# A change to a kernel

A Trainium2 kernel in Tile for eight cores. Each change is traced through the code before it is run; then its result is given, and at the end why.

## The inputs

From the reference program:

~~~python
D_MODEL = 1024
BATCH = 1
SEQ = 256
DEPTH = 2
CTX_LEN = 256
GRID_W = 64
N_HEADS = 8
HEAD_DIM = 64
ATT_W = N_HEADS * HEAD_DIM
WIN_ROWS = 8
WIN_COLS = 16
HY_W = 512
HY_ORDER = 2
HY_SHORT = 3
HY_EMB = 33
HY_BANDS = (HY_EMB - 1) // 2
HY_FILT = 64
HY_DECAY_TARGET = 1e-2
HY_FAST_PCT = 0.3
HY_SLOW_PCT = 1.5
HY_MAX_DECAY = math.log(HY_DECAY_TARGET) / HY_FAST_PCT
HY_MIN_DECAY = math.log(HY_DECAY_TARGET) / HY_SLOW_PCT
HY_DECAY_SHIFT = 0.05
PROJ_W = 3 * ATT_W + 3 * HY_W + 2 * D_MODEL
D_FF = 2816
N_EXPERTS = 8
TOP_K = 2
N_DENSE = (DEPTH + 1) // 2
N_MOE = DEPTH // 2
N_MOD = 6
EPS = 1e-6
kernel_name = "hybrid_na_hyena_moe_dit_block"
~~~

The reference program's inputs, by name, type and shape, before any split over the cores:

~~~text
x: bfloat16 [1, 256, 1024]
c: bfloat16 [1, 1024]
ctx: bfloat16 [1, 256, 1024]
c_ctx: bfloat16 [1024]
w_mod: bfloat16 [2, 1024, 6144]
b_mod: bfloat16 [2, 6144]
norm1_g: bfloat16 [2, 1024]
norm2_g: bfloat16 [2, 1024]
w_in: bfloat16 [2, 1024, 5120]
rpb: bfloat16 [2, 8, 15, 31]
hy_conv_w: bfloat16 [2, 3, 1536]
hy_conv_b: bfloat16 [2, 1536]
hy_w1: bfloat16 [2, 33, 64]
hy_b1: bfloat16 [2, 64]
hy_w2: bfloat16 [2, 64, 64]
hy_b2: bfloat16 [2, 64]
hy_w3: bfloat16 [2, 64, 1024]
hy_freq: bfloat16 [2, 2, 64]
hy_bias: bfloat16 [2, 2, 512]
w_pa: bfloat16 [2, 512, 1024]
w_pb: bfloat16 [2, 512, 1024]
w_o: bfloat16 [2, 1024, 1024]
ffn_w1: bfloat16 [1, 1024, 2816]
ffn_w3: bfloat16 [1, 1024, 2816]
ffn_w2: bfloat16 [1, 2816, 1024]
moe_router: bfloat16 [1, 1024, 8]
moe_w1: bfloat16 [1, 8, 1024, 2816]
moe_w3: bfloat16 [1, 8, 1024, 2816]
moe_w2: bfloat16 [1, 8, 2816, 1024]
final_g: bfloat16 [1024]
~~~

## The kernel

This version passes the check below. Parts that the changes do not touch are left out, as marked.

~~~python
import math
import numpy as np
import ml_dtypes
from concourse import mybir
import concourse.bass as bass
BF = mybir.dt.bfloat16
F32 = mybir.dt.float32
F16 = mybir.dt.float16
F32R = mybir.dt.float32r
ACT = mybir.ActivationFunctionType
ALU = mybir.AluOpType
AX = mybir.AxisListType
G8 = [list(range(8))]
EPS = 1e-6
C8 = ("core_a", "core_b", "hbm")
NEG = -1e30
FSET = {"fw1", "fw3", "fw2", "ysl", "ysc", "ogc", "mgc", "PTc", "cvb0c", "cvb1c", "cvb2c", "cvfc", "ztc",
        "ht1c", "ht2c", "hYc", "htfc", "hzc", "oc", "m1c", "m2c", "mc", "ft1l", "fs1l", "ft3l", "ft1c", "fs1c", "ft3c",
        "ffgl", "ffgc", "prc0", "prc1"}
def input_shard_spec():
    return {
        "c": (None, C8),
# ... lines 23 to 36 left out
def _bf(a):
    return np.ascontiguousarray(np.asarray(a, np.float32).astype(ml_dtypes.bfloat16))
def _h(a):
    return np.ascontiguousarray(np.asarray(a, np.float32).astype(np.float16))
def _f(a):
    return np.ascontiguousarray(np.asarray(a, np.float32))
# ... lines 43 to 51 left out
    pos = np.arange(256, dtype=np.float32)
# ... lines 53 to 58 left out
    win = np.exp(-dist[:, None] * rates[None, :]) + 0.05
    win = win.reshape(2, 128, 2, 8, 64).transpose(3, 1, 0, 2, 4).reshape(8, 128, 256)
# ... lines 61 to 65 left out
    ident = np.eye(128)
# ... lines 67 to 70 left out
def kernel(tc, ins, outs):
    from contextlib import ExitStack
    with ExitStack() as es:
        _body(tc, ins, outs, es)
def _body(tc, ins, outs, es):
    nc = tc.nc
    V, S, P, T = nc.vector, nc.scalar, nc.gpsimd, nc.tensor
    dma = nc.sync.dma_start
# ... lines 79 to 83 left out
    dpool = es.enter_context(tc.tile_pool(name="dr", bufs=1, space=bass.MemoryType.DRAM))
    pools = {}
    def mt(shape, dt=BF, name="t", tag=None, pool=None):
        tag = tag or name
        pool = pool or pools.get("F" if tag in FSET else None, pm)
        return pool.tile(shape, dt, name=name, tag=tag)
    def pt(name="mm", shape=(128, 512), dt=F32, bufs=5):
        return ps.tile(list(shape), dt, name=name, tag=name, bufs=bufs)
    def ptr(shape, dt=BF):
        return ps.tile(list(shape), dt, name="tr", tag="tr", bufs=3)
    epool_cm = tc.sbuf_pool(name="early", bufs=1)
    ep = epool_cm.__enter__()
    def et(shape, dt=BF, name="t"):
        return ep.tile(shape, dt, name=name, tag=name)
    adma = nc.scalar.dma_start
    PI = math.pi
    craw = et([128, 2], BF, "craw")
    dma(out=craw[:, 0:1], in_=ins["c"].rearrange("o p -> p o"))
    dma(out=craw[:, 1:2], in_=ins["c_ctx"].rearrange("(p o) -> p o", o=1))
    wmf = ins["w_mod"]
    def load_wm(i):
        t = ep.tile([128, 2048], BF, name=f"wm{i}", tag="wm", bufs=2)
        dma(out=t[:], in_=wmf[i // 3, :, (i % 3) * 2048:(i % 3 + 1) * 2048])
        return t
# ... lines 108 to 110 left out
    ident = blk[:, 0:128]
# ... lines 112 to 122 left out
        dma(out=xt[:, 2 * s:2 * s + 2, :], in_=ins[nm][0].rearrange("(t p) d -> p t d", p=128))
    dma(out=blh[:, 0:128], in_=dr["blh"][:, 0:128])
# ... lines 125 to 139 left out
    win = [et([128, 8, 640], BF, "win0"), mt([128, 8, 640], BF, "win1")]
    PIECES = [(0, 1536, 64), (64, 0, 64), (128, 2048, 64), (192, 512, 64), (256, 2560, 64), (320, 1024, 64),
              (384, 3072, 128), (512, 4096, 128)]
    def load_win(l):
        wv = ins["w_in"][l].rearrange("(k p) f -> p k f", p=128)
        for d0, s0, w in PIECES:
            dma(out=win[l][:, :, d0:d0 + w], in_=wv[:, :, bass.ds(pid * w + s0, w)])
    load_win(0)
    dma(out=blh[:, 128:896], in_=dr["blh"][:, 128:896])
    hw3b = et([128, 2, 64], BF, "hw3b")
    for l in range(2):
        dma(out=hw3b[l * 64:l * 64 + 64], in_=ins["hy_w3"][l].rearrange("k (o c) -> k o c", o=2)[:, :, bass.ds(pid * 64, 64)])
    cW = et([128, 2, 128], BF, "cW")
    dma(out=cW[:], in_=dr["cW"][bass.ds(pid, 1), :, :].rearrange("o p (t f) -> p (o t) f", t=2))
    hrow = et([28, 64], BF, "hrow")
    dma(out=hrow[0:18, :], in_=ins["hy_conv_w"].rearrange("l j (s c) -> (l j s) c", s=3)[:, bass.ds(pid * 64, 64)])
    dma(out=hrow[18:24, :], in_=ins["hy_conv_b"].rearrange("l (s c) -> (l s) c", s=3)[:, bass.ds(pid * 64, 64)])
    dma(out=hrow[24:28, :], in_=ins["hy_bias"].rearrange("l o c -> (l o) c")[:, bass.ds(pid * 64, 64)])
    rpd = dpool.tile([30, 64, 128], BF, name="rpd")
    dma(out=rpd[:, :, :], in_=rp[:].unsqueeze(1).to_broadcast([30, 64, 128]))
    cI = mt([96, 4, 256], F16, "cI")
    dma(out=cI[:], in_=dr["cI"][:, :].rearrange("p (q f) -> p q f", q=4))
    oh = mt([128, 8], F32, "oh")
    dma(out=oh[:], in_=dr["oh"][bass.ds(pid, 1), :, :].rearrange("o p e -> p (o e)"))
    xo = et([128, 4, 128], BF, "xo")
    for s, nm in enumerate(("x", "ctx")):
        dma(out=xo[:, 2 * s:2 * s + 2, :],
            in_=ins[nm][0].rearrange("(t p) d -> p t d", p=128)[:, :, bass.ds(pid * 128, 128)])
    bm = mt([128, 2, 2, 256], BF, "bm")
    def load_bm(l):
        for r in range(4):
            base = rpd[:, :, :]
            src = bass.AP(base.tensor, base.offset + (l * 15 + 7 - r) * 8192 + 63, [[127, 64], [8192, 4], [1, 64]])
            p0 = (r % 2) * 64
            dma(out=bm[p0:p0 + 64, l, r // 2, :].rearrange("p (i k) -> p i k", i=4), in_=src)
    load_bm(0)
    wpab = [None, None]
    wo = [None, None]
    def load_merge(l):
        wpab[l] = mt([128, 8, 128], BF, "wpab")
        wo[l] = mt([128, 8, 128], BF, "wo")
        dma(out=wpab[l][0:64], in_=ins["w_pb"][l].rearrange("(r c) f -> c r f", c=64))
        dma(out=wpab[l][64:128], in_=ins["w_pa"][l].rearrange("(r c) f -> c r f", c=64))
        dma(out=wo[l][:], in_=ins["w_o"][l].rearrange("(k p) f -> p k f", p=128))
    FT = [(0, 128), (128, 128), (256, 96)]
    def allgather(dst, src, pat="R p f -> S p R f", stream=None):
        with tc.collective(replica_groups=G8, shared_outs=[dst], sems=1, stream=stream) as cc:
            (recv,) = cc.sems
            inc = cc.remote_dma_broadcast_einops(dst, src, remote_sem=recv, repeat=pat)
            cc.wait_inc(recv, inc, acquire=[dst])
    def alltoall(dst, src, pat="R p S f -> S p R f", stream=None):
        with tc.collective(replica_groups=G8, shared_outs=[dst], sems=1, stream=stream) as cc:
            (recv,) = cc.sems
            inc = cc.remote_dma_broadcast_einops(dst, src, remote_sem=recv, rearrange=pat)
            cc.wait_inc(recv, inc, acquire=[dst])
    def tt(e, out, a, b, op):
        return e.tensor_tensor(out=out, in0=a, in1=b, op=op)
    def ts(e, out, a, s1, op0, s2=None, op1=None):
        if op1 is None:
            return e.tensor_scalar(out=out, in0=a, scalar1=s1, scalar2=None, op0=op0)
        return e.tensor_scalar(out=out, in0=a, scalar1=s1, scalar2=s2, op0=op0, op1=op1)
    def stt(out, a, sc, b, op0, op1):
        return V.scalar_tensor_tensor(out=out, in0=a, scalar=sc, in1=b, op0=op0, op1=op1)
    mhalf = mt([128, 1], F32, "mhalf")
    V.memset(mhalf[:], -0.5)
    def rpow(out, a):
        return P.tensor_tensor(out=out, in0=a, in1=mhalf[:].to_broadcast(list(a.shape)), op=ALU.pow)
    M, A, SUB = ALU.mult, ALU.add, ALU.subtract
    def act(out, in_, f, **kw):
        return S.activation(out, in_, f, **kw)
    onesq = mt([128, 128], BF, "onesq")
    V.memset(onesq[:], 1.0)
    ones16 = mt([128, 16], BF, "ones16")
    V.memset(ones16[:], 1.0 / 16384.0)
    identf = mt([128, 128], F32, "identf")
    onesr = mt([128, 128], F32R, "onesr")
    V.tensor_copy(onesr[:], onesq[:])
    PEE = mybir.EngineType.PE
    cs = mt([128, 2], F16, "cs")
    act(cs[:], craw[:], ACT.Silu)
    mp = pt()
    for j in range(16):
        T.matmul(mp[:, 2 * j:2 * j + 2], lhsT=wm0[:, j * 128:(j + 1) * 128], rhs=cs[:], start=True, stop=True)
    ms0 = et([128, 32], F32, "ms0")
    V.tensor_copy(ms0[:], mp[:, 0:32])
    mg0 = et([128, 8, 32], F32, "mg0")
    allgather(mg0[:], ms0[:])
    V.tensor_copy(identf[:], ident)
    trp = ptr([128, 128])
    T.transpose(trp[:], rows[:], ident)
    bT = mt([128, 128], F32, "bT")
    V.tensor_copy(bT[:], trp[:])
    h1 = et([128, 8, 512], F16, "h1")
    ss = mt([128, 4], F32, "ss")
    xn = et([128, 4, 1024], F16, "xn")
    scr = win[1][:].rearrange("p k f -> p (k f)")
    junk, junkv = scr[:, 0:1024], scr[:, 1024:2048]
    rs = mt([128, 4], F32, "rs")
    for s in (1, 0):
        q0, q1 = 2 * s, 2 * s + 1
        act(junk, xt[:, q0, :], ACT.Square, accum_out=ss[:, q0:q0 + 1])
        V.scalar_tensor_tensor(out=junkv, in0=xt[:, q1, :], scalar=1.0, in1=xt[:, q1, :], op0=M, op1=M,
                               accum_out=ss[:, q1:q1 + 1])
        c2 = slice(2 * s, 2 * s + 2)
        ts(V, rs[:, c2], ss[:, c2], 1.0 / 1024, M, EPS, A)
        rpow(rs[:, c2], rs[:, c2])
        for q in (q0, q1):
            ts(V, xn[:, q, :], xt[:, q, :], rs[:, q:q + 1], M)
    hfp = ptr([128, 4])
    T.transpose(hfp[:], hfrow[:], ident[0:4, 0:4])
    hf = mt([128, 4], F32, "hf")
    V.tensor_copy(hf[:], hfp[:])
    fb = mt([128, 2], F32, "fb")
    tt(V, fb[:], hf[:, 0:2], hf[:, 2:4], M)
    hw1 = et([33, 128], F32, "hw1")
    V.tensor_copy(hw1[:], hw1b[:].rearrange("k l f -> k (l f)"))
    hw2 = et([128, 128], F32, "hw2")
    V.tensor_copy(hw2[:], hw2b[:])
    def sine(dst, psrc, o):
        arg = et([128, 256], F32, "sarg")
        ts(V, arg[:], psrc, hf[:, 2 + o:3 + o], M, fb[:, o:o + 1], A)
        kk = et([128, 256], F32, "skk")
        ts(V, kk[:], arg[:], 1.0 / (2 * PI), M, 12582912.0, A)
        ts(V, kk[:], kk[:], 12582912.0, SUB, -2 * PI, M)
        tt(V, arg[:], arg[:], kk[:], A)
        ts(V, arg[:], arg[:], 3.1415925, ALU.min, -3.1415925, ALU.max)
        act(dst, arg[:], ACT.Sin)
# ... lines 267 to 276 left out
    V.tensor_reduce(out=red0[:], in_=mg0[:].rearrange("p r c -> p c r"), axis=AX.X, op=A)
# ... lines 278 to 301 left out
    HA = mt([96, 2, 2, 4, 64], F16, "HA")
    HB = mt([96, 2, 2, 4, 64], F16, "HB")
    def filters():
# ... lines 305 to 313 left out
        for l in range(2):
            p4 = pt()
            for q in range(4):
                for t2 in range(2):
                    T.matmul(p4[0:96, q * 128:(q + 1) * 128], lhsT=cF[:, t2, q * 96:(q + 1) * 96], rhs=hw[:, l, t2, :],
                             start=(t2 == 0), stop=(t2 == 1))
            pv = p4[0:96, :].rearrange("p (q o c) -> p o q c", q=4, o=2)
            for d in range(2):
                act(HA[:, l, :, 2 * d:2 * d + 2, :], pv[:, :, 0:2, :], ACT.Copy, scale=1.0 / 16)
            act(HB[:, l, :, 2:4, :], pv[:, :, 2:4, :], ACT.Copy, scale=1.0 / 16)
            act(HB[:, l, :, 0:2, :], pv[:, :, 2:4, :], ACT.Copy, scale=-1.0 / 16)
    def mask_bias(l):
        for qt in range(2):
            tt(V, bm[:, l, qt, :].rearrange("p (i k) -> p i k", i=4),
               bm[:, l, qt, :].rearrange("p (i k) -> p i k", i=4),
               cmask.unsqueeze(1).to_broadcast([128, 4, 64]), ALU.min)
    xres = [mt([128, 256], F32, "xr0"), mt([128, 256], F32, "xr1")]
    def own_x():
        for s in range(2):
            tp = ptr([128, 256])
            for q in range(2):
                T.transpose(tp[:, q * 128:(q + 1) * 128], xo[:, 2 * s + q, :], ident)
            act(xres[s][:], tp[:], ACT.Copy)
    ms1 = et([128, 160], F32, "ms1")
    mg1 = et([128, 8, 160], F32, "mg1")
    red1 = et([128, 160], F32, "red1")
    def mods_rest():
        mp2 = pt()
        n = 0
        for i in range(1, 6):
            w = load_wm(i)
            for j in range(16):
                T.matmul(mp2[:, 2 * n:2 * n + 2], lhsT=w[:, j * 128:(j + 1) * 128], rhs=cs[:], start=True, stop=True)
                n += 1
        V.tensor_copy(ms1[:], mp2[:, 0:160])
        allgather(mg1[:], ms1[:])
        V.tensor_reduce(out=red1[:], in_=mg1[:].rearrange("p r c -> p c r"), axis=AX.X, op=A)
        tt(V, Mod[:].rearrange("p l j s -> p (l j) s")[:, 16:96, :], red1[:].rearrange("p (j s) -> p j s", s=2),
           bT[:, 16:96].unsqueeze(2).to_broadcast([128, 80, 2]), A)
    def scale_q(l):
        ts(P, win[l][:, :, 64:128], win[l][:, :, 64:128], 0.125, M)
    def cw(l, j, s):
        i = (l * 3 + j) * 3 + s
        return hc[:, i:i + 1]
    def cb(l, s):
        return hc[:, 18 + 3 * l + s:19 + 3 * l + s]
    def hbias(l, o):
        return hc[:, 24 + 2 * l + o:25 + 2 * l + o]
    NAMES = ("l", "c")
    def proj(l, s, rhs, rstd, bias, full=True):
        n = NAMES[s]
        u = []
        for m in range(3):
            pp = pt()
            ut = mt([128, 256], F16, f"u{m}{n}")
            if full:
                for k in range(8):
                    T.matmul(pp[:, 0:256], lhsT=win[l][:, k, m * 128:(m + 1) * 128], rhs=rhs(k),
                             start=(k == 0), stop=(k == 7))
                sl = slice(0, 128)
            else:
                if m == 0:
                    u.append(None)
                    continue
                for k in range(8):
                    T.matmul(pp[64:128, 0:256], lhsT=win[l][:, k, m * 128 + 64:(m + 1) * 128], rhs=rhs(k),
                             start=(k == 0), stop=(k == 7))
                sl = slice(64, 128)
            if rstd is None:
                act(ut[sl, :], pp[sl, 0:256], ACT.Copy)
            else:
                tmp = mt([128, 256], F16, f"utmp{n}")
                tt(V, tmp[sl, :], pp[sl, 0:256], rstd[sl, :], M)
                ts(V, ut[sl, :], tmp[sl, :], bias[sl, m, s:s + 1], A)
            u.append(ut)
        g = []
        if full:
            for m in (3, 4):
                pp = pt()
                for k in range(8):
                    T.matmul(pp[:, 0:256], lhsT=win[l][:, k, m * 128:(m + 1) * 128], rhs=rhs(k),
                             start=(k == 0), stop=(k == 7))
                gt = mt([128, 256], F16, f"g{m}{n}")
                if rstd is None:
                    act(gt[:], pp[:, 0:256], ACT.Tanh, scale=0.5)
                else:
                    tmp = mt([128, 256], F32, f"gtmp{n}")
                    tt(V, tmp[:], pp[:, 0:256], rstd[:], M)
                    act(gt[:], tmp[:], ACT.Tanh, scale=0.5, bias=bias[:, m, s:s + 1])
                ts(V, gt[:], gt[:], 1.0, A, (1.0 / 32, 2.0)[m - 3], M)
                g.append(gt)
        return u, g
    def vtok(u2, s):
        n = NAMES[s]
        tp = ptr([128, 2, 64], F16)
        for q in range(2):
            T.transpose(tp[:, q, :], u2[64:128, q * 128:(q + 1) * 128], identh[64:128, 64:128])
        vt = mt([128, 2, 64], F16, f"vt{n}")
        act(vt[:], tp[:], ACT.Copy)
        return vt
    def attention(l, s, u, kv, o):
        n = NAMES[s]
        nk = len(kv)
        PT = mt([128, 2 * nk, 256], F16, f"PT{n}")
# ... lines 418 to 444 left out
    def hyena(l, s, u, o):
# ... lines 446 to 457 left out
        for od in range(2):
# ... lines 459 to 471 left out
            Y = mt([96, 4, 64], F16, f"hY{n}")
            tt(V, t1[:], up[0:96, 0:256], HA[:, l, od].rearrange("p q c -> p (q c)"), M)
            tt(V, t2_[:], up[0:96, 128:384], HB[:, l, od].rearrange("p q c -> p (q c)"), M)
            tt(V, Y[:].rearrange("p q c -> p (q c)"), t1[:], t2_[:], A)
            yp = pt()
            for q in range(4):
# ... lines 478 to 480 left out
            if od == 0:
                z2 = mt([64, 256], F16, f"hz{n}")
                tt(V, z2[:], tf[:], cv[1][:], M)
                zin = z2
            else:
                tt(V, o[0:64, :], tf[:], cv[2][:], M)
    def merge(l, s, o, g, gate):
        n = NAMES[s]
        og = mt([128, 8, 256], F16, f"og{n}")
        allgather(og[:], o[:], stream=n)
        pb, pa = pt(), pt()
        for r in range(8):
            T.matmul(pb[:, 0:256], lhsT=wpab[l][0:64, r, :], rhs=og[0:64, r, :], start=(r == 0), stop=(r == 7))
            T.matmul(pa[:, 0:256], lhsT=wpab[l][64:128, r, :], rhs=og[64:128, r, :], start=(r == 0), stop=(r == 7))
        m1 = mt([128, 256], F32, f"m1{n}")
        m2 = mt([128, 256], F32, f"m2{n}")
        m = mt([128, 256], F16, f"m{n}")
        tt(V, m1[:], g[0][:], pa[:, 0:256], M)
        tt(V, m2[:], g[1][:], pb[:, 0:256], M)
        tt(V, m[:], m1[:], m2[:], A)
        mg = mt([128, 8, 256], F16, f"mg{n}")
        allgather(mg[:], m[:], stream=n)
        pw = pt()
        for k in range(8):
            T.matmul(pw[:, 0:256], lhsT=wo[l][:, k, :], rhs=mg[:, k, :], start=(k == 0), stop=(k == 7))
        stt(xres[s][:], pw[:, 0:256], gate, xres[s][:], M, A)
    def send_x(s, scale):
        n = NAMES[s]
        xa = mt([128, 256], BF, f"xa{n}")
        ts(V, xa[:], xres[s][:], scale, M)
        sq = mt([128, 256], BF, f"sq{n}")
        act(sq[:], xres[s][:], ACT.Square)
        xg = mt([128, 8, 256], BF, f"xg{n}")
        allgather(xg[:], xa[:], stream=n)
        sp = pt()
        T.matmul(sp[0:16, 0:256], lhsT=ones16[:], rhs=sq[:], start=True, stop=True)
        sr = mt([16, 256], BF, f"sr{n}")
        V.tensor_copy(sr[:], sp[0:16, 0:256])
        sg = mt([128, 256], BF, f"sg{n}")
        allgather(sg[:], sr[:], pat="R p f -> S (R p) f", stream=n)
        rp_ = pt()
        for q in range(2):
            T.matmul(rp_[:, q:q + 1], lhsT=sg[:, q * 128:(q + 1) * 128], rhs=onesq[:, 0:1], start=True, stop=True)
        r2 = mt([128, 2], F32, f"r2{n}")
        ts(V, r2[:], rp_[:, 0:2], EPS, A)
        rpow(r2[:], r2[:])
        dgr = mt([128, 2, 128], F32R, f"dgr{n}", tag="dgr")
        for q in range(2):
            ts(V, dgr[:, q, :], identf[:], r2[:, q:q + 1], M)
        rb = pt()
        T.matmul(rb[:, 0:256], lhsT=onesr[:], rhs=dgr[:].rearrange("p q t -> p (q t)"), start=True, stop=True)
        rstd = mt([128, 256], F32, f"rstd{n}")
        act(rstd[:], rb[:, 0:256], ACT.Copy)
        return xg, rstd
    def ffn0(s, xg, rstd, bias):
        n = NAMES[s]
        gt = mt([128, 3, 256], BF, f"ffg{n}")
        for i, (o, w) in enumerate(FT):
            p1, p3 = pt(), pt()
            for k in range(8):
                T.matmul(p1[0:w, 0:256], lhsT=fw1[:, k, o:o + w], rhs=xg[:, k, :], start=(k == 0), stop=(k == 7))
            for k in range(8):
                T.matmul(p3[0:w, 0:256], lhsT=fw3[:, k, o:o + w], rhs=xg[:, k, :], start=(k == 0), stop=(k == 7))
            t1 = mt([128, 256], F32, f"ft1{n}")
            s1 = mt([128, 256], F32, f"fs1{n}")
            t3 = mt([128, 256], F32, f"ft3{n}")
            tt(V, t1[0:w, :], p1[0:w, 0:256], rstd[0:w, :], M)
            act(s1[0:w, :], t1[0:w, :], ACT.Silu, bias=bias[0:w, i, s:s + 1])
            tt(V, t3[0:w, :], p3[0:w, 0:256], rstd[0:w, :], M)
            stt(gt[0:w, i, :], t3[0:w, :], bias[0:w, 3 + i, s:s + 1], s1[0:w, :], A, M)
        ys = mt([128, 8, 256], BF, f"ys{n}")
        for d2 in range(4):
            pp = pt()
            for h in range(2):
                dk = 2 * d2 + h
                for i, (o, w) in enumerate(FT):
                    T.matmul(pp[:, h * 256:(h + 1) * 256], lhsT=fw2[0:w, i, dk * 128:(dk + 1) * 128],
                             rhs=gt[0:w, i, :], start=(i == 0), stop=(i == 2))
            dst = ys[:, 2 * d2:2 * d2 + 2, :].rearrange("p a b -> p (a b)")
            if d2 % 2 == 0:
                act(dst, pp[:], ACT.Copy)
            else:
                V.tensor_copy(dst, pp[:])
        yr = mt([128, 8, 256], BF, f"og{n}")
        alltoall(yr[:], ys[:], stream=n)
        pp = pt()
        for r in range(8):
            T.matmul(pp[:, 0:256], lhsT=ident, rhs=yr[:, r, :], start=(r == 0), stop=(r == 7))
        stt(xres[s][:], pp[:, 0:256], own(0, 5, s), xres[s][:], M, A)
    ownM = mt([128, 2, 6, 2], F32, "ownM")
    ownG = mt([128, 32 // 8, 1], F32, "ownG")
    def own(l, m, s):
        return ownM[:, l, m, s:s + 1]
    def bias_cols(w, cols, shift, name):
        bp = pt()
        for i, (wt, o, wd) in enumerate(cols):
            for k in range(8):
                T.matmul(bp[0:wd, 2 * i:2 * i + 2], lhsT=wt[:, k, o:o + wd], rhs=shift[:, k, :],
                         start=(k == 0), stop=(k == 7))
        b = mt([128, len(cols), 2], F32, name)
        nn = len(cols)
        V.memset(b[:], 0.0)
        for i, (wt, o, wd) in enumerate(cols):
            V.tensor_copy(b[0:wd, i, :], bp[0:wd, 2 * i:2 * i + 2])
        return b
    scale_q(0)
    hs = lambda s: (lambda k: h1[:, k, s * 256:(s + 1) * 256])
    uc, gc = proj(0, 1, hs(1), None, None)
    ul, gl = proj(0, 0, hs(0), None, None)
# ... lines 590 to 598 left out
    dma(out=rt[:], in_=ins["moe_router"][0])
    tmpo = et([128, 24, 8], F32, "tmpo")
    tt(V, tmpo[:].rearrange("p (a s) e -> p a s e", s=2),
       Mod[:].rearrange("p l (m k) s -> p (l m) s k", k=8),
       oh[:].unsqueeze(1).unsqueeze(1).to_broadcast([128, 12, 2, 8]), M)
    V.tensor_reduce(out=ownM[:].rearrange("p l m s -> p (l m s)"), in_=tmpo[:], axis=AX.X, op=A)
    tt(V, tmpo[:, 0:4, :], bT[:, 96:128].rearrange("p (a e) -> p a e", e=8),
       oh[:].unsqueeze(1).to_broadcast([128, 4, 8]), M)
    V.tensor_reduce(out=ownG[:].rearrange("p a o -> p (a o)"), in_=tmpo[:, 0:4, :], axis=AX.X, op=A)
    oA = mt([128, 3, 2], F32, "oA")
    for i, (l, m, gi) in enumerate(((0, 4, 2), (1, 1, 1), (1, 4, 3))):
        ts(V, oA[:, i, :], ownM[:, l, m, :], 1.0, A, ownG[:, gi, :], M)
    hg = mt([128, 2, 2], F32, "hg")
    for l in range(2):
        ts(V, hg[:, l, :], ownM[:, l, 2, :], 16.0, M)
    sh20 = mt([128, 8, 2], F16, "sh20")
    V.tensor_copy(sh20[:], Mod[:, 0, 24:32, :])
# ... lines 616 to 619 left out
    pools["F"] = fpool_cm.__enter__()
    fw1 = mt([128, 8, 352], BF, "fw1")
    fw3 = mt([128, 8, 352], BF, "fw3")
    fw2 = mt([128, 3, 1024], BF, "fw2")
    dma(out=fw1[:], in_=ins["ffn_w1"][0].rearrange("(k p) f -> p k f", p=128))
    dma(out=fw3[:], in_=ins["ffn_w3"][0].rearrange("(k p) f -> p k f", p=128))
    for i, (o, n) in enumerate(FT):
        dma(out=fw2[0:n, i, :], in_=ins["ffn_w2"][0, o:o + n, :])
    mw1 = mt([128, 8, 2816], BF, "mw1")
    mw3a = mt([128, 4, 2816], BF, "mw3a")
    w1v = ins["moe_w1"][0, 0].rearrange("(k p) f -> p k f", p=128)
    w3v = ins["moe_w3"][0, 0].rearrange("(k p) f -> p k f", p=128)
    for k in range(8):
        dma(out=mw1[:, k, :], in_=w1v[:, k, :])
    for k in range(4):
        dma(out=mw3a[:, k, :], in_=w3v[:, k, :])
    vc = vtok(uc[2], 1)
    vl = vtok(ul[2], 0)
    ol = mt([128, 256], F16, "ol")
    oc = mt([128, 256], F16, "oc")
    attention(0, 0, ul, [(ul[1], vl), (uc[1], vc)], ol)
    hyena(0, 0, ul, ol)
    attention(0, 1, uc, [(uc[1], vc)], oc)
    hyena(0, 1, uc, oc)
    bf0 = bias_cols(None, [(fw1, o, w) for o, w in FT] + [(fw3, o, w) for o, w in FT], sh20, "bf0")
    merge(0, 0, ol, gl, hg[:, 0, 0:1])
    merge(0, 1, oc, gc, hg[:, 0, 1:2])
    xs = [send_x(0, oA[:, 0, 0:1]), send_x(1, oA[:, 0, 1:2])]
    scale_q(1)
    for s in (0, 1):
        ffn0(s, xs[s][0], xs[s][1], bf0)
    load_merge(1)
    fpool_cm.__exit__(None, None, None)
    del pools["F"]
    lp = es.enter_context(tc.sbuf_pool(name="late", bufs=1, reuse_waits="tile"))
    mw3b = lp.tile([128, 4, 2816], BF, name="mw3b")
    for k in range(4):
        dma(out=mw3b[:, k, :], in_=w3v[:, 4 + k, :])
    mw2 = lp.tile([128, 22, 1024], BF, name="mw2")
    w2v = ins["moe_w2"][0, 0].rearrange("(k p) f -> p k f", p=128)
    for k in range(0, 22, 2):
        dma(out=mw2[:, k:k + 2, :], in_=w2v[:, k:k + 2, :])
    bp1 = bias_cols(None, [(win[1], m * 128, 128) for m in range(5)], sh11, "bp1")
    ts(V, bp1[:, 3:5, :], bp1[:, 3:5, :], 0.5, M)
    xs = [send_x(0, oA[:, 1, 0:1]), send_x(1, oA[:, 1, 1:2])]
    uc, _ = proj(1, 1, lambda k: xs[1][0][:, k, :], xs[1][1], bp1, full=False)
    ul, gl = proj(1, 0, lambda k: xs[0][0][:, k, :], xs[0][1], bp1)
    vc = vtok(uc[2], 1)
    vl = vtok(ul[2], 0)
    ol = mt([128, 256], F16, "ol")
    attention(1, 0, ul, [(ul[1], vl), (uc[1], vc)], ol)
    hyena(1, 0, ul, ol)
    merge(1, 0, ol, gl, hg[:, 1, 0:1])
    x3 = xres[0]
    sh2 = mt([128, 8], F32, "sh2")
    V.tensor_copy(sh2[:], Mod[:, 1, 24:32, 0])
    shb = mt([128, 128], BF, "shb")
    ts(V, shb[:], onesq[:], own(1, 3, 0), M)
    xa = mt([128, 256], BF, "xal")
    ts(V, xa[:], x3[:], oA[:, 2, 0:1], M)
    sq = mt([128, 256], BF, "sql")
    act(sq[:], x3[:], ACT.Square)
    rpp = pt()
    for q in range(2):
        T.matmul(rpp[:, q * 9:q * 9 + 8], lhsT=xa[:, q * 128:(q + 1) * 128], rhs=rt[:], start=True, stop=True)
        T.matmul(rpp[:, q * 9 + 8:q * 9 + 9], lhsT=sq[:, q * 128:(q + 1) * 128], rhs=onesq[:, 0:1], start=True, stop=True)
    T.matmul(rpp[:, 18:26], lhsT=shb[:], rhs=rt[:], start=True, stop=True)
    rl = mt([128, 26], F32, "rl")
    V.tensor_copy(rl[:], rpp[:, 0:26])
    rg = mt([128, 8, 26], F32, "rg")
    allgather(rg[:], rl[:], stream="l")
    tp = ptr([128, 2, 128])
    for q in range(2):
        T.transpose(tp[:, q, :], xa[:, q * 128:(q + 1) * 128], ident)
    xtk = mt([128, 256], BF, "xtk", tag="u0l")
    act(xtk[:], tp[:].rearrange("p a b -> p (a b)"), ACT.Copy)
    xtg = mt([128, 8, 2, 128], BF, "xgl")
    allgather(xtg[:].rearrange("p r a b -> p r (a b)"), xtk[:], stream="l")
    rr = mt([128, 26], F32, "rr")
    V.tensor_reduce(out=rr[:], in_=rg[:].rearrange("p r c -> p c r"), axis=AX.X, op=A)
    rstd = mt([128, 2], F32, "rst2")
    ssv = rr[:, 0:18].rearrange("p (t c) -> p t c", t=2)
    ts(V, rstd[:], ssv[:, :, 8], 1.0 / 1024, M, EPS, A)
    rpow(rstd[:], rstd[:])
    lg = mt([128, 2, 8], F32, "lg")
    m8 = mt([128, 2, 8], F32, "m8")
    lo = mt([128, 2], F32, "lo")
    l8 = mt([128, 2, 8], F32, "l8")
    for q in range(2):
        stt(lg[:, q, :], ssv[:, q, 0:8], rstd[:, q:q + 1], rr[:, 18:26], M, A)
        V.max(m8[:, q, :], lg[:, q, :])
    tt(V, l8[:], lg[:], oh[:].unsqueeze(1).to_broadcast([128, 2, 8]), M)
    V.tensor_reduce(out=lo[:], in_=l8[:], axis=AX.X, op=A)
    msk = mt([128, 2], F32, "msk")
    tt(V, msk[:], lo[:], m8[:, :, 1], ALU.is_ge)
    mskb = mt([128, 2], BF, "mskb")
    V.tensor_copy(mskb[:], msk[:])
    dd = mt([128, 2], F32, "dd")
    tt(V, dd[:], m8[:, :, 0], m8[:, :, 1], A)
    stt(dd[:], lo[:], 2.0, dd[:], M, SUB)
    gw = mt([128, 2], F32, "gw")
    act(gw[:], dd[:], ACT.Tanh, scale=0.5)
    ts(V, gw[:], gw[:], 0.5, M, 0.5, A)
    tt(V, gw[:], gw[:], msk[:], M)
    rm = mt([128, 2], F32, "rm")
    tt(V, rm[:], rstd[:], msk[:], M)
    cp = pt()
    T.matmul(cp[:, 0:1], lhsT=tri, rhs=mskb[:, 0:1], start=True, stop=True)
    T.matmul(cp[:, 1:2], lhsT=onesq[:], rhs=mskb[:, 0:1], start=True, stop=False)
    T.matmul(cp[:, 1:2], lhsT=tri, rhs=mskb[:, 1:2], start=False, stop=True)
    pos = mt([128, 2], F32, "pos")
    V.tensor_copy(pos[:], cp[:, 0:2])
    io = mt([128, 256], F32, "io", tag="dgr")
    P.iota(io[:], pattern=[[1, 256]], base=1, channel_multiplier=0, allow_small_or_imprecise_dtypes=True)
    Pg = mt([128, 2, 256], BF, "Pg", tag="rstdl")
    Pw = mt([128, 2, 256], BF, "Pw", tag="m1l")
    for q in range(2):
        ts(V, Pg[:, q, :], io[:], pos[:, q:q + 1], ALU.is_equal, rm[:, q:q + 1], M)
        ts(V, Pw[:, q, :], io[:], pos[:, q:q + 1], ALU.is_equal, gw[:, q:q + 1], M)
    NB = 2
    CB = 128
    hgT = mt([128, 8, CB], BF, "hgT", tag="PTl")
    sgt = mt([128, 4, CB], F32, "sgt", tag="wpab")
    gff = mt([128, 22, CB], BF, "gff", tag="win1")
    PwT = mt([128, NB, 256], BF, "PwT", tag="m2l")
    yg = mt([128, NB, 1024], BF, "yg", tag="mgl")
    for b in range(NB):
        bs = slice(b * CB, (b + 1) * CB)
        tp = ptr([128, 256])
        for q in range(2):
            T.transpose(tp[:, q * 128:(q + 1) * 128], Pw[:, q, bs], ident)
        act(PwT[:, b, :], tp[:], ACT.Copy)
        for k4 in range(2):
            pp = pt()
            for kk in range(4):
                k = 4 * k4 + kk
                for q in range(2):
                    T.matmul(pp[:, kk * CB:(kk + 1) * CB], lhsT=xtg[:, k, q, :], rhs=Pg[:, q, bs],
                             start=(q == 0), stop=(q == 1))
            tt(V, hgT[:, 4 * k4:4 * k4 + 4, :], pp[:].rearrange("p (k c) -> p k c", k=4),
               sh2[:, 4 * k4:4 * k4 + 4].unsqueeze(2).to_broadcast([128, 4, CB]), A)
        for f0 in range(0, 22, 4):
            nf = min(4, 22 - f0)
            p1, p3 = pt(), pt()
            for wi, pp in ((0, p1), (1, p3)):
                for fi in range(nf):
                    f = f0 + fi
                    for k in range(8):
                        wt = mw1[:, k] if wi == 0 else (mw3a[:, k] if k < 4 else mw3b[:, k - 4])
                        T.matmul(pp[:, fi * CB:(fi + 1) * CB], lhsT=wt[:, f * 128:(f + 1) * 128],
                                 rhs=hgT[:, k, :], start=(k == 0), stop=(k == 7))
            sv = sgt[:, 0:nf, :].rearrange("p a b -> p (a b)")
            act(sv, p1[:, 0:nf * CB], ACT.Silu)
            tt(V, gff[:, f0:f0 + nf, :].rearrange("p a b -> p (a b)"), sv, p3[:, 0:nf * CB], M)
        for h in range(2):
            pp = pt()
            for f in range(22):
                T.matmul(pp[:], lhsT=gff[:, f, :], rhs=mw2[:, f, h * 512:(h + 1) * 512], start=(f == 0), stop=(f == 21))
            act(yg[:, b, h * 512:(h + 1) * 512], pp[:], ACT.Copy)
    yt = mt([128, 8, 2, 128], BF, "ytm", tag="xgl")
    for q in range(2):
        for h in range(2):
            pp = pt()
            for b in range(NB):
                T.matmul(pp[:], lhsT=PwT[:, b, q * 128:(q + 1) * 128], rhs=yg[:, b, h * 512:(h + 1) * 512],
                         start=(b == 0), stop=(b == NB - 1))
            V.tensor_copy(yt[:, 4 * h:4 * h + 4, q, :], pp[:].rearrange("p (a b) -> p a b", a=4))
    yr = mt([128, 8, 256], BF, "ogl")
    alltoall(yr[:], yt[:].rearrange("p r a b -> p r (a b)"), stream="l")
    xp = pt()
    for q in range(2):
        T.transpose(xp[:, q * 128:(q + 1) * 128], x3[:, q * 128:(q + 1) * 128], identf[:])
    x3t = mt([128, 256], F32, "x3t", tag="gtmpl")
    act(x3t[:], xp[:, 0:256], ACT.Copy)
    dg = mt([128, 128], BF, "dg")
    dgl = mt([128, 128], F32, "dgl", tag="cvb2l")
    onesf = mt([128, 128], F32, "onesf", tag="cvb1l")
    V.memset(onesf[:], 1.0)
    ts(V, dgl[:], identf[:], own(1, 5, 0), M)
    gp = pt()
    T.matmul(gp[:, 0:128], lhsT=onesf[:], rhs=dgl[:], start=True, stop=True)
    grow = mt([128, 128], F32, "grow", tag="ht1l")
    act(grow[:], gp[:, 0:128], ACT.Copy)
    yp = pt()
    for r in range(8):
        T.matmul(yp[:, 0:256], lhsT=ident, rhs=yr[:, r, :], start=(r == 0), stop=(r == 7))
    yv = mt([128, 2, 128], F32, "yv", tag="cvfl")
    tt(V, yv[:], yp[:, 0:256].rearrange("p (a b) -> p a b", a=2), grow[:].unsqueeze(1).to_broadcast([128, 2, 128]), M)
    x4 = mt([128, 256], BF, "x4", tag="u1l")
    tt(V, x4[:], yv[:].rearrange("p a b -> p (a b)"), x3t[:], A)
    xf = mt([128, 8, 2, 128], BF, "xf", tag="mgl")
    allgather(xf[:].rearrange("p r a b -> p r (a b)"), x4[:], stream="l")
    gf = mt([128, 1024], BF, "gf", tag="HA")
    fg = ins["final_g"]
    dma(out=gf[:], in_=fg.rearrange("(o d) -> o d", o=1).to_broadcast([128, 1024]))
    fin = mt([128, 2, 1024], BF, "fin", tag="xgc")
    fss = mt([128, 2], F32, "fss")
    junk2 = mt([128, 1024], BF, "junk2", tag="bm")
    for q in range(2):
        act(junk2[:].rearrange("p (r d) -> p r d", r=8), xf[:, :, q, :], ACT.Square, accum_out=fss[:, q:q + 1])
    ts(V, fss[:], fss[:], 1.0 / 1024, M, EPS, A)
    rpow(fss[:], fss[:])
    ov = outs[0][0].rearrange("(t p) d -> p t d", p=128)
# ... lines 823 to 825 left out
        dma(out=ov[:, q, :], in_=fin[:, q, :])
~~~

## The check

Each version is built for the chip and then run in the instruction-level simulator with its race detector on. The run must end, and the outputs must be finite and agree with the reference within bounds. A version can fail by a data race, a semaphore race, a deadlock, NaN or inf, wrong values, a read of memory that it has not written, or a refusal by the build. The simulator fills memory that was never written with NaN and refuses most reads of bytes that still belong to an earlier tile. Tile gives a tile its slot at its first write; tiles of one tag take their slots in the order in which the code first writes them, while other ready work may be reordered; a deadlock over slots is found when the kernel is built. The race detector takes semaphore waits and drains, with what follows from them, as order. Queue order serves between TensorE's matmuls and transposes, except in the row-tile case below; on another engine it does not order a compute instruction's write after an earlier compute instruction's read, whatever the distance. It also counts as data races, when nothing orders them, two engines on one PSUM bank and 32-partition quadrant, reads included; two matmuls from different row tiles of one tiling mode into one bank and quadrant; and two Pool instructions in which different Q7 cores both read or both write the same 16 partitions, the cores being counted from each operand's start partition. A wait on an engine's compute instruction covers its earlier compute instructions. Most reads of SBUF or PSUM bytes last written under another tensor's name are refused, padding included.

## Change 1, to the kernel above

~~~diff
--- before.py
+++ after.py
@@ -182,11 +182,22 @@
         dma(out=wpab[l][64:128], in_=ins["w_pa"][l].rearrange("(r c) f -> c r f", c=64))
         dma(out=wo[l][:], in_=ins["w_o"][l].rearrange("(k p) f -> p k f", p=128))
     FT = [(0, 128), (128, 128), (256, 96)]
+    wq, wdone = [], []
+    info = mybir.DependencyInfo(mybir.DependencyClass.Sync, mybir.DependencyReason.DATA)
+    def wflush(n, gate):
+        for i in range(min(n, len(wq))):
+            d, src = wq.pop(0)
+            ins_ = dma(out=d, in_=src)
+            if len(wdone) > 1:
+                tc.add_manual_dep(ins_.ins, wdone[-2].ins.name, info, reason="weight queue")
+            if i < 2 and gate is not None:
+                tc.add_manual_dep(ins_.ins, gate.ins.name, info, reason="weight gate")
+            wdone.append(ins_)
     def allgather(dst, src, pat="R p f -> S p R f", stream=None):
         with tc.collective(replica_groups=G8, shared_outs=[dst], sems=1, stream=stream) as cc:
             (recv,) = cc.sems
             inc = cc.remote_dma_broadcast_einops(dst, src, remote_sem=recv, repeat=pat)
-            cc.wait_inc(recv, inc, acquire=[dst])
+            return cc.wait_inc(recv, inc, acquire=[dst])
     def alltoall(dst, src, pat="R p S f -> S p R f", stream=None):
         with tc.collective(replica_groups=G8, shared_outs=[dst], sems=1, stream=stream) as cc:
             (recv,) = cc.sems
@@ -209,8 +220,6 @@
         return S.activation(out, in_, f, **kw)
     onesq = mt([128, 128], BF, "onesq")
     V.memset(onesq[:], 1.0)
-    ones16 = mt([128, 16], BF, "ones16")
-    V.memset(ones16[:], 1.0 / 16384.0)
     identf = mt([128, 128], F32, "identf")
     onesr = mt([128, 128], F32R, "onesr")
     V.tensor_copy(onesr[:], onesq[:])
@@ -360,7 +369,7 @@
     def hbias(l, o):
         return hc[:, 24 + 2 * l + o:25 + 2 * l + o]
     NAMES = ("l", "c")
-    def proj(l, s, rhs, rstd, bias, full=True):
+    def proj(l, s, rhs, rstd, bias, full=True, gate=None):
         n = NAMES[s]
         u = []
         for m in range(3):
@@ -368,8 +377,10 @@
             ut = mt([128, 256], F16, f"u{m}{n}")
             if full:
                 for k in range(8):
-                    T.matmul(pp[:, 0:256], lhsT=win[l][:, k, m * 128:(m + 1) * 128], rhs=rhs(k),
-                             start=(k == 0), stop=(k == 7))
+                    mm = T.matmul(pp[:, 0:256], lhsT=win[l][:, k, m * 128:(m + 1) * 128], rhs=rhs(k),
+                                  start=(k == 0), stop=(k == 7))
+                if m == 0 and gate:
+                    gate(mm)
                 sl = slice(0, 128)
             else:
                 if m == 0:
@@ -506,23 +517,19 @@
         stt(xres[s][:], pw[:, 0:256], gate, xres[s][:], M, A)
     def send_x(s, scale):
         n = NAMES[s]
-        xa = mt([128, 256], BF, f"xa{n}")
-        ts(V, xa[:], xres[s][:], scale, M)
+        xa = mt([128, 260], BF, f"xa{n}")
         sq = mt([128, 256], BF, f"sq{n}")
         act(sq[:], xres[s][:], ACT.Square)
-        xg = mt([128, 8, 256], BF, f"xg{n}")
-        allgather(xg[:], xa[:], stream=n)
+        ts(V, xa[:, 0:256], xres[s][:], scale, M)
         sp = pt()
-        T.matmul(sp[0:16, 0:256], lhsT=ones16[:], rhs=sq[:], start=True, stop=True)
-        sr = mt([16, 256], BF, f"sr{n}")
-        V.tensor_copy(sr[:], sp[0:16, 0:256])
-        sg = mt([128, 256], BF, f"sg{n}")
-        allgather(sg[:], sr[:], pat="R p f -> S (R p) f", stream=n)
-        rp_ = pt()
         for q in range(2):
-            T.matmul(rp_[:, q:q + 1], lhsT=sg[:, q * 128:(q + 1) * 128], rhs=onesq[:, 0:1], start=True, stop=True)
+            T.matmul(sp[:, q:q + 1], lhsT=sq[:, q * 128:(q + 1) * 128], rhs=onesq[:, 0:1], start=True, stop=True)
+        V.tensor_copy(xa[:, 256:260].bitcast(F32), sp[:, 0:2])
+        xg = mt([128, 8, 260], BF, f"xg{n}")
+        wi = allgather(xg[:], xa[:], stream=n)
         r2 = mt([128, 2], F32, f"r2{n}")
-        ts(V, r2[:], rp_[:, 0:2], EPS, A)
+        V.tensor_reduce(out=r2[:], in_=xg[:, :, 256:260].bitcast(F32).rearrange("p r c -> p c r"), axis=AX.X, op=A)
+        ts(V, r2[:], r2[:], 1.0 / 1024, M, EPS, A)
         rpow(r2[:], r2[:])
         dgr = mt([128, 2, 128], F32R, f"dgr{n}", tag="dgr")
         for q in range(2):
@@ -531,16 +538,18 @@
         T.matmul(rb[:, 0:256], lhsT=onesr[:], rhs=dgr[:].rearrange("p q t -> p (q t)"), start=True, stop=True)
         rstd = mt([128, 256], F32, f"rstd{n}")
         act(rstd[:], rb[:, 0:256], ACT.Copy)
-        return xg, rstd
+        return xg[:, :, 0:256], rstd
     def ffn0(s, xg, rstd, bias):
         n = NAMES[s]
         gt = mt([128, 3, 256], BF, f"ffg{n}")
         for i, (o, w) in enumerate(FT):
             p1, p3 = pt(), pt()
             for k in range(8):
-                T.matmul(p1[0:w, 0:256], lhsT=fw1[:, k, o:o + w], rhs=xg[:, k, :], start=(k == 0), stop=(k == 7))
+                mm = T.matmul(p1[0:w, 0:256], lhsT=fw1[:, k, o:o + w], rhs=xg[:, k, :], start=(k == 0), stop=(k == 7))
             for k in range(8):
                 T.matmul(p3[0:w, 0:256], lhsT=fw3[:, k, o:o + w], rhs=xg[:, k, :], start=(k == 0), stop=(k == 7))
+            if s == 1 and i == 0:
+                wflush(12, mm)
             t1 = mt([128, 256], F32, f"ft1{n}")
             s1 = mt([128, 256], F32, f"fs1{n}")
             t3 = mt([128, 256], F32, f"ft3{n}")
@@ -629,10 +638,14 @@
     mw3a = mt([128, 4, 2816], BF, "mw3a")
     w1v = ins["moe_w1"][0, 0].rearrange("(k p) f -> p k f", p=128)
     w3v = ins["moe_w3"][0, 0].rearrange("(k p) f -> p k f", p=128)
+    HF = 1408
     for k in range(8):
-        dma(out=mw1[:, k, :], in_=w1v[:, k, :])
+        for h in range(2):
+            wq.append((mw1[:, k, h * HF:(h + 1) * HF], w1v[:, k, h * HF:(h + 1) * HF]))
     for k in range(4):
-        dma(out=mw3a[:, k, :], in_=w3v[:, k, :])
+        for h in range(2):
+            wq.append((mw3a[:, k, h * HF:(h + 1) * HF], w3v[:, k, h * HF:(h + 1) * HF]))
+    wflush(8, None)
     vc = vtok(uc[2], 1)
     vl = vtok(ul[2], 0)
     ol = mt([128, 256], F16, "ol")
@@ -654,16 +667,17 @@
     lp = es.enter_context(tc.sbuf_pool(name="late", bufs=1, reuse_waits="tile"))
     mw3b = lp.tile([128, 4, 2816], BF, name="mw3b")
     for k in range(4):
-        dma(out=mw3b[:, k, :], in_=w3v[:, 4 + k, :])
+        for h in range(2):
+            wq.append((mw3b[:, k, h * HF:(h + 1) * HF], w3v[:, 4 + k, h * HF:(h + 1) * HF]))
     mw2 = lp.tile([128, 22, 1024], BF, name="mw2")
     w2v = ins["moe_w2"][0, 0].rearrange("(k p) f -> p k f", p=128)
-    for k in range(0, 22, 2):
-        dma(out=mw2[:, k:k + 2, :], in_=w2v[:, k:k + 2, :])
+    for k in range(22):
+        wq.append((mw2[:, k, :], w2v[:, k, :]))
     bp1 = bias_cols(None, [(win[1], m * 128, 128) for m in range(5)], sh11, "bp1")
     ts(V, bp1[:, 3:5, :], bp1[:, 3:5, :], 0.5, M)
     xs = [send_x(0, oA[:, 1, 0:1]), send_x(1, oA[:, 1, 1:2])]
     uc, _ = proj(1, 1, lambda k: xs[1][0][:, k, :], xs[1][1], bp1, full=False)
-    ul, gl = proj(1, 0, lambda k: xs[0][0][:, k, :], xs[0][1], bp1)
+    ul, gl = proj(1, 0, lambda k: xs[0][0][:, k, :], xs[0][1], bp1, gate=lambda mm: wflush(20, mm))
     vc = vtok(uc[2], 1)
     vl = vtok(ul[2], 0)
     ol = mt([128, 256], F16, "ol")
@@ -727,8 +741,12 @@
     T.matmul(cp[:, 0:1], lhsT=tri, rhs=mskb[:, 0:1], start=True, stop=True)
     T.matmul(cp[:, 1:2], lhsT=onesq[:], rhs=mskb[:, 0:1], start=True, stop=False)
     T.matmul(cp[:, 1:2], lhsT=tri, rhs=mskb[:, 1:2], start=False, stop=True)
-    pos = mt([128, 2], F32, "pos")
-    V.tensor_copy(pos[:], cp[:, 0:2])
+    for q in range(2):
+        T.matmul(cp[:, 2:3], lhsT=onesq[:], rhs=mskb[:, q:q + 1], start=(q == 0), stop=(q == 1))
+    pos = mt([128, 3], F32, "pos")
+    V.tensor_copy(pos[:], cp[:, 0:3])
+    cnti = mt([1, 1], mybir.dt.int32, "cnti")
+    V.tensor_copy(cnti[:], pos[0:1, 2:3])
     io = mt([128, 256], F32, "io", tag="dgr")
     P.iota(io[:], pattern=[[1, 256]], base=1, channel_multiplier=0, allow_small_or_imprecise_dtypes=True)
     Pg = mt([128, 2, 256], BF, "Pg", tag="rstdl")
@@ -736,28 +754,27 @@
     for q in range(2):
         ts(V, Pg[:, q, :], io[:], pos[:, q:q + 1], ALU.is_equal, rm[:, q:q + 1], M)
         ts(V, Pw[:, q, :], io[:], pos[:, q:q + 1], ALU.is_equal, gw[:, q:q + 1], M)
-    NB = 2
-    CB = 128
-    hgT = mt([128, 8, CB], BF, "hgT", tag="PTl")
-    sgt = mt([128, 4, CB], F32, "sgt", tag="wpab")
-    gff = mt([128, 22, CB], BF, "gff", tag="win1")
-    PwT = mt([128, NB, 256], BF, "PwT", tag="m2l")
-    yg = mt([128, NB, 1024], BF, "yg", tag="mgl")
-    for b in range(NB):
-        bs = slice(b * CB, (b + 1) * CB)
+    hgT = mt([128, 8, 128], BF, "hgT", tag="PTl")
+    sgt = mt([128, 4, 128], F32, "sgt", tag="wpab")
+    gff = mt([128, 22, 128], BF, "gff", tag="win1")
+    PwT = mt([128, 256], BF, "PwT", tag="m2l")
+    yg = mt([128, 1024], BF, "yg", tag="mgl")
+    yt = mt([128, 8, 2, 128], BF, "ytm", tag="ogl")
+    def expert(lo, cb, first):
+        bs = slice(lo, lo + cb)
+        for k4 in range(2):
+            pp = pt()
+            pv = pp[:, 0:4 * cb].rearrange("p (k c) -> p k c", k=4)
+            for kk in range(4):
+                for q in range(2):
+                    T.matmul(pv[:, kk, :], lhsT=xtg[:, 4 * k4 + kk, q, :], rhs=Pg[:, q, bs],
+                             start=(q == 0), stop=(q == 1))
+            tt(V, hgT[:, 4 * k4:4 * k4 + 4, 0:cb], pv,
+               sh2[:, 4 * k4:4 * k4 + 4].unsqueeze(2).to_broadcast([128, 4, cb]), A)
         tp = ptr([128, 256])
         for q in range(2):
-            T.transpose(tp[:, q * 128:(q + 1) * 128], Pw[:, q, bs], ident)
-        act(PwT[:, b, :], tp[:], ACT.Copy)
-        for k4 in range(2):
-            pp = pt()
-            for kk in range(4):
-                k = 4 * k4 + kk
-                for q in range(2):
-                    T.matmul(pp[:, kk * CB:(kk + 1) * CB], lhsT=xtg[:, k, q, :], rhs=Pg[:, q, bs],
-                             start=(q == 0), stop=(q == 1))
-            tt(V, hgT[:, 4 * k4:4 * k4 + 4, :], pp[:].rearrange("p (k c) -> p k c", k=4),
-               sh2[:, 4 * k4:4 * k4 + 4].unsqueeze(2).to_broadcast([128, 4, CB]), A)
+            T.transpose(tp[0:cb, q * 128:(q + 1) * 128], Pw[:, q, bs], ident)
+        act(PwT[0:cb, :], tp[0:cb, :], ACT.Copy)
         for f0 in range(0, 22, 4):
             nf = min(4, 22 - f0)
             p1, p3 = pt(), pt()
@@ -766,25 +783,39 @@
                     f = f0 + fi
                     for k in range(8):
                         wt = mw1[:, k] if wi == 0 else (mw3a[:, k] if k < 4 else mw3b[:, k - 4])
-                        T.matmul(pp[:, fi * CB:(fi + 1) * CB], lhsT=wt[:, f * 128:(f + 1) * 128],
-                                 rhs=hgT[:, k, :], start=(k == 0), stop=(k == 7))
-            sv = sgt[:, 0:nf, :].rearrange("p a b -> p (a b)")
-            act(sv, p1[:, 0:nf * CB], ACT.Silu)
-            tt(V, gff[:, f0:f0 + nf, :].rearrange("p a b -> p (a b)"), sv, p3[:, 0:nf * CB], M)
+                        mm = T.matmul(pp[:, fi * cb:(fi + 1) * cb], lhsT=wt[:, f * 128:(f + 1) * 128],
+                                      rhs=hgT[:, k, 0:cb], start=(k == 0), stop=(k == 7))
+            if first and f0 == 0:
+                wflush(99, mm)
+            act(sgt[:, 0:nf, 0:cb], p1[:, 0:nf * cb].rearrange("p (f c) -> p f c", c=cb), ACT.Silu)
+            tt(V, gff[:, f0:f0 + nf, 0:cb], sgt[:, 0:nf, 0:cb], p3[:, 0:nf * cb].rearrange("p (f c) -> p f c", c=cb), M)
         for h in range(2):
             pp = pt()
             for f in range(22):
-                T.matmul(pp[:], lhsT=gff[:, f, :], rhs=mw2[:, f, h * 512:(h + 1) * 512], start=(f == 0), stop=(f == 21))
-            act(yg[:, b, h * 512:(h + 1) * 512], pp[:], ACT.Copy)
-    yt = mt([128, 8, 2, 128], BF, "ytm", tag="xgl")
-    for q in range(2):
+                T.matmul(pp[0:cb, :], lhsT=gff[:, f, 0:cb], rhs=mw2[:, f, h * 512:(h + 1) * 512],
+                         start=(f == 0), stop=(f == 21))
+            act(yg[0:cb, h * 512:(h + 1) * 512], pp[0:cb, :], ACT.Copy)
         for h in range(2):
-            pp = pt()
-            for b in range(NB):
-                T.matmul(pp[:], lhsT=PwT[:, b, q * 128:(q + 1) * 128], rhs=yg[:, b, h * 512:(h + 1) * 512],
-                         start=(b == 0), stop=(b == NB - 1))
-            V.tensor_copy(yt[:, 4 * h:4 * h + 4, q, :], pp[:].rearrange("p (a b) -> p a b", a=4))
-    yr = mt([128, 8, 256], BF, "ogl")
+            for q in range(2):
+                pp = pt()
+                T.matmul(pp[:], lhsT=PwT[0:cb, q * 128:(q + 1) * 128], rhs=yg[0:cb, h * 512:(h + 1) * 512],
+                         start=True, stop=True)
+                d = yt[:, 4 * h:4 * h + 4, q, :]
+                pv = pp[:].rearrange("p (a b) -> p a b", a=4)
+                if not first:
+                    tt(V, d, pv, d, A)
+                elif q:
+                    act(d, pv, ACT.Copy)
+                else:
+                    V.tensor_copy(d, pv)
+    EC = 96
+    cnt = nc.values_load(cnti[0:1, 0:1], engines=[mybir.EngineType.PE, mybir.EngineType.DVE, mybir.EngineType.Activation],
+                         min_val=0, max_val=256)
+    expert(0, EC, True)
+    with tc.If(cnt > EC):
+        expert(EC, 128, False)
+        expert(EC + 128, 128 - EC, False)
+    yr = mt([128, 8, 256], BF, "yrl", tag="xgl")
     alltoall(yr[:], yt[:].rearrange("p r a b -> p r (a b)"), stream="l")
     xp = pt()
     for q in range(2):
~~~

### Trace

1. The diff in order.
   - `wq`, `wdone`, `info`, `wflush`: a host-side list of weight DMAs with manual dependencies. `allgather` now returns the wait.
   - `ones16` is removed. `proj` gains `gate`.
   - `send_x`: `xa` becomes [128,260], `xg` becomes [128,8,260], and `sr`, `sg` and the second collective go.
   - `ffn0`: flushes 12 entries at s == 1, i == 0.
   - The weight loads of `mw1`, `mw3a`, `mw3b` and `mw2` are queued.
   - Routing: column 2 of `cp`, `pos` [128,3], `cnti` int32.
   - `expert(lo, cb, first)` replaces the block loop; `values_load` and `tc.If` guard the second and third calls. `yt` takes tag `ogl`, `yr` takes tag `xgl`.

2. Is every weight written before its first read? `mw1` queues 8*2 = 16 entries and `mw3a` 4*2 = 8, so 24. `wflush(8, None)` sends `mw1` k 0..3, leaving 16. In `ffn0` at s = 1, i = 0, `wflush(12, mm)` sends `mw1` k 4..7 (8) and `mw3a` k 0..1 (4), leaving 4. Then `mw3b` adds 8 and `mw2` adds 22, so 34. The gate in `proj(1, 0, ...)` fires at m = 0 since `full` is True: `wflush(20, mm)` sends the 4 `mw3a`, 8 `mw3b` and `mw2` k 0..7. `wflush(99, mm)` at f0 = 0 sends the last 14, `mw2` k 8..21. The first read of `mw2` stands after the f0 loop in the code, and `mw1`, `mw3a` and `mw3b` are complete before `expert` starts. The halves 0:1408 and 1408:2816 cover each row. No weight is read unwritten.

3. Can the manual dependencies close a cycle? DMA n waits for DMA n-2 (`wdone[-2]` is taken before the append), and the first two of a flush wait for `mm`. Each target stands earlier in the code, if the first argument is the waiting instruction. The gate matmul at f0 = 0 reads `mw3b`, already flushed, and none of the 14 entries gated by it. The `ffn0` gate reads `fw1`, not the queued weights. The `proj` gate reads `win[1]` and `xg`. A DMA that waits at the head of the sync queue holds later ones, such as `load_merge(1)`, but those are needed only by later work. Every edge points backward in program order.

4. Does the late pool still get its bytes safely? `mw3b` and `mw2` are now first written in `proj(1, 0, ...)`, later than before and after `fpool_cm.__exit__`. The pool's `reuse_waits="tile"` applies at that first write, whose predecessors in the F pool have all been written and read by then. Space: the two `xg` tags grow by 64 B each and the two `xa` tags by 32 B each with padding, while two `sr` and two `sg` tags of 512 B each and `ones16` disappear. The total falls.

5. `send_x`: are the bytes of `xa` all written, and is the view legal? `ts` writes columns 0:256; `xa[:, 256:260].bitcast(F32)` is two fp32 at byte 512, a multiple of 4. In `xg` a row is 520 B, so the fp32 step between ranks is 130 and the offset 128, again aligned. `tensor_copy` reads `sp[:, 0:2]` from PSUM and writes SBUF, legal for VectorE. All 260 columns are written before the collective reads `xa`.

6. Are the two statistic matmuls sound? Each has `start=True` on its own column of one bank. The second clears the bank's bits, not the data, as the Trainium skill's PSUM page states, and neither column is accumulated further. `sq[:, q*128:...]` as lhsT puts token q*128+p on partition p, and K sums the 128 own channels. The reduce over r adds 8 ranks, then 1/1024 gives the mean. The old path had 1/16384 copied over 16 rows: 16/16384 = 1/1024. `EPS` is added after. `dgr` and `rb` then use `r2` as before, so the value is the same up to rounding.

7. Could fp32 bits carried in a bf16 tensor show up as NaN? The low half of an fp32 read as bf16 may have an all-ones exponent. Only the collective, which moves bytes without a cast between equal dtypes, touches columns 256:260 under bf16. The matmuls and `ffn0` receive `xg[:, :, 0:256]`; the reduce reads them as fp32. No arithmetic sees those halves. Whether the simulator inspects DMA payloads is not shown, which leaves some risk.

8. Routing count. `cp[:, 2:3]` opens its group after the column 1 group has ended on TensorE, so clearing bits in the bank harms nothing. The all-ones lhsT gives every partition the total. `pos[:, 2]` goes from 0 to 256 exactly, and the fp32 to int32 copy is exact. `cnti` is written on partition 0 and read there. `pos[:, 0:2]` is unchanged. The registers are loaded on PE, DVE and Activation.

9. Which engines run inside the If? With `first` False: matmuls and transposes (PE), `tt` (DVE), `act` for `PwT`, SiLU and `yg` (Activation). `wflush` is skipped, and the ACT/DVE evacuation of `yt` becomes `tt(V, d, pv, d, A)`. No Pool instruction, DMA or collective stands there. The count differs from core to core, so a collective inside could have hung; `alltoall` is outside. Engines match the list.

10. Block ranges: lo = 0, cb = 96; lo = 96, cb = 128; lo = 224, cb = 32. They cover 256 slots once, and slots number from 1 as `io` has base 1, so column j holds position j+1. A count of 96 fits columns 0..95, and `cnt > 96` takes the rest. `lo` as a parameter shadows the tile `lo` only inside the function.

11. `expert` by hand, cb = 96: `pv` covers 4*96 = 384 fp32, inside one bank; each kk group ends at q = 1 before the next starts. `hgT[:, :, 0:96]` is written fully (two k4 trips of 4) and read with the same range. p1 holds nf*96, with nf = 4 for five trips, then 2. `sgt[:, 0:nf, 0:cb]` and `gff[..., 0:cb]` match their readers. `pp[0:96, :]`, `yg[0:96]`, `PwT[0:96]` and `tp[0:96]` agree. cb = 128 rewrites those tiles in full width, cb = 32 reads only 0:32. No unwritten lane is reached.

12. Does K = 32 or 96 create row-tile conflicts? Every such matmul starts at partition 0, so it uses the first row tile, and each output tile `pp` receives a single `start=True, stop=True` matmul there. Two row tiles in one bank do not occur.

13. `yt` first trip: (h, q) over 2x2 writes all of [128,8,2,128], q = 0 from DVE and q = 1 from ACT into disjoint bytes. In the If, DVE adds in place over equal ranges. Could DVE read ACT's bytes early? The same tile is named, so Tile orders it.

14. Tag order. `ogl`: `og` of `merge(1, 0)` is read before `yt` is first written. `xgl`: `xg`, then `xtg`, then `yr`; `xtg` has its last reads in the If, and `alltoall` follows them. A peer may write this core's `yr` only through `shared_outs`, which covers the slot's readiness. `xf` on `mgl` follows the last read of `yg`; `fin` needs 4096 B in `xgc`'s 4160 B. `PwT` on `m2l` (512 of 1024 B), `hgT` on `PTl` (2048 B), `sgt` on `wpab` and `gff` on `win1` fit as well.

15. The removed `ones16`, `sr` and `sg` have no other printed reader. Left-out lines (_tables, attention, filters, hyena, input_shard_spec, mods_rest) may hold one, which cannot be seen.

16. Weighing: no certain fault was met. The riskiest new access is the read of `xtg`, `Pg` and `yt` inside a branch whose direction can differ per core, followed by remote writes into the slot of `xtg`; the line that closes it is `alltoall(yr[:], ..., stream="l")`, placed outside the If with `shared_outs=[dst]`. The remaining doubts are the builder's treatment of the If and the fp32 bits in bf16 transport. The forecast is a pass.

Verdict before the run: it passes the check (chance of passing: 77 in 100).

### Result

The version produced NaN or inf.

~~~text
concourse.bass_interp.WorkerFailure: Worker process crashed during simulation: 5 (exit code 1), 6 (exit code 1), 7 (exit code 1)
Worker 5 raised bass_rust.NonfiniteError: xal_1070 has 1 nan elements, 0.0030048076923076925%
(The other workers' errors are in this exception's `raised`, and on stderr.)
~~~

## Trying a fix

Step 7 names this: 0.0030048% is one of 128*260 = 33280 bf16 elements of `xal`, an fp32 sum's low half beside 256 finite columns. The repair keeps the exact sum but declares `xa` and `xg` as F32; the payload's bf16 views then stay valid.

~~~diff
--- before.py
+++ after.py
@@ -518,16 +518,16 @@
     def send_x(s, scale):
         n = NAMES[s]
-        xa = mt([128, 260], BF, f"xa{n}")
+        xa = mt([128, 130], F32, f"xa{n}")
         sq = mt([128, 256], BF, f"sq{n}")
         act(sq[:], xres[s][:], ACT.Square)
-        ts(V, xa[:, 0:256], xres[s][:], scale, M)
+        ts(V, xa[:, 0:128].bitcast(BF), xres[s][:], scale, M)
         sp = pt()
         for q in range(2):
             T.matmul(sp[:, q:q + 1], lhsT=sq[:, q * 128:(q + 1) * 128], rhs=onesq[:, 0:1], start=True, stop=True)
-        V.tensor_copy(xa[:, 256:260].bitcast(F32), sp[:, 0:2])
-        xg = mt([128, 8, 260], BF, f"xg{n}")
+        V.tensor_copy(xa[:, 128:130], sp[:, 0:2])
+        xg = mt([128, 8, 130], F32, f"xg{n}")
         wi = allgather(xg[:], xa[:], stream=n)
         r2 = mt([128, 2], F32, f"r2{n}")
-        V.tensor_reduce(out=r2[:], in_=xg[:, :, 256:260].bitcast(F32).rearrange("p r c -> p c r"), axis=AX.X, op=A)
+        V.tensor_reduce(out=r2[:], in_=xg[:, :, 128:130].rearrange("p r c -> p c r"), axis=AX.X, op=A)
         ts(V, r2[:], r2[:], 1.0 / 1024, M, EPS, A)
         rpow(r2[:], r2[:])
@@ -539,5 +539,5 @@
         rstd = mt([128, 256], F32, f"rstd{n}")
         act(rstd[:], rb[:, 0:256], ACT.Copy)
-        return xg[:, :, 0:256], rstd
+        return xg[:, :, 0:128].bitcast(BF), rstd
     def ffn0(s, xg, rstd, bias):
         n = NAMES[s]
~~~

An fp32 word made of two finite bf16 values takes its exponent from the upper one, so it is finite; the sums are real fp32. Rows stay 520 bytes, so tags and space do not change. The new risk is `bitcast(BF)` of a strided slice, whose last dimension must double to 256. The code after `send_x`, above all the If, may still hide a fault. A pass is the likelier outcome. Chance of passing: 78 in 100.

The patched version passed the check.

The run confirms that the F32 tiles build, that the check accepts both bf16 views, and that the code after `send_x`, the If included, passes; the patched version was not run on a chip. The same bytes lie at the same offsets and the same arithmetic reads them, so the patch only quiets the check. It gives up no overlap and no part of the change. The run does not show whether `cnt > EC` was true on any core.

## Why change 1 failed

The message counts one NaN among 33280 elements, which is the whole of `xal` as bf16. So the simulator did not judge the sums in fp32, the dtype of the view that wrote them. Bf16 is both the declared dtype of the tile and the dtype in which the collective reads it, and the runs do not separate the two, since the patch changed both. The likely reader is `allgather(xg[:], xa[:], stream=n)`, the only printed access of the whole tile as BF; the message names no instruction. Before the change `xa` held only bf16 results, and the statistic travelled as rounded bf16 in `sr` and `sg`.

On a chip only the checker objects: the matmuls take `xg[:, :, 0:256]`, and the reduce reads the same bytes as fp32.

The trace in hindsight. Step 7 reached the exact place, "fp32 bits carried in a bf16 tensor", and noted that a low half may have an all-ones exponent. It then closed on "No arithmetic sees those halves" and shrank the rest to "some risk". It left open whether the simulator inspects DMA payloads and gave that little weight, although the check asks that no NaN or inf turn up and the collective's source and destination are both BF views over columns 256:260.

It also did not count. 128 partitions times 2 sums, four `send_x` calls and eight cores make 8192 low halves. With evenly spread low bits, at 1 in 256, some 32 would be expected; that estimate was available from the printed shapes. Step 5 tested alignment of the bitcast and nothing about the declared dtype.

Step 16 therefore ranked the branch and the `xtg` slot above this write. Step 15 lists `mods_rest` among the left-out lines, but its body is printed in full and names none of the three removed tiles. The failing run stopped at this tile and left the branch untested; the patched version keeps that code and passed.

To carry over. When a change packs fp32 values into a bf16 tile through a bitcast and then hands the whole tile on as bf16, estimate how often a low half has an all-ones exponent. A finiteness check that takes the elements as bf16 reports such a half even if no arithmetic uses it.
